# A change to a kernel

A Trainium2 kernel in raw Bass. Each change is traced through the code before it is run; then its result is given, and at the end why.

## The inputs

From the reference program:

~~~python
D_MODEL = 1024
BATCH = 1
SEQ = 1024
DEPTH = 2
RET_HEADS = 4
RET_DK = 128
RET_DV = 256
RET_CHUNK = 128
RET_THETA = 10000.0
DIL_HEADS = 8
DIL_HD = 64
DIL_PAIRS = ((128, 1), (512, 4), (2048, 16))
DIL_BLOCK = 128
ROPE_THETA = 500000.0
ROPE_DIMS = DIL_HD // 4
GDN_HEADS = 8
GDN_DK = 128
GDN_DV = 128
GDN_CHUNK = 64
GDN_CONV = 4
D_FF = 2816
FFN_CONV = 3
DN_ALPHA = (2.0 * DEPTH) ** 0.25
DN_BETA = (8.0 * DEPTH) ** -0.25
EPS = 1e-5
N_EVEN = (DEPTH + 1) // 2
N_ODD = DEPTH // 2
RET_QK_W = RET_HEADS * RET_DK
RET_V_W = RET_HEADS * RET_DV
DIL_W = DIL_HEADS * DIL_HD
EV_IN = 2 * RET_QK_W + 2 * RET_V_W + 3 * DIL_W
EV_MIX = RET_V_W + DIL_W
GDN_W = GDN_HEADS * GDN_DK
OD_IN = 4 * GDN_W + 2 * GDN_HEADS
kernel_name = "hybrid_retention_dilated_gdn_deepnorm"
F32 = jnp.float32
_drawn_inputs = setup_inputs
def setup_inputs(seed: int = 0) -> dict:
    key = jax.random.key(seed)
    ks = jax.random.split(key, 20)
    nrm = lambda kk, shape, scale: jax.random.normal(kk, shape, F32) * scale
    x = nrm(ks[0], (BATCH, SEQ, D_MODEL), 1.0)
    start = jax.random.randint(ks[1], (BATCH, 1), 0, 4096, dtype=jnp.int32)
    positions = start + jnp.arange(SEQ, dtype=jnp.int32)[None, :]
    ev_w_in = nrm(ks[2], (N_EVEN, D_MODEL, EV_IN), D_MODEL ** -0.5)
    ev_w_out = nrm(ks[3], (N_EVEN, EV_MIX, D_MODEL), EV_MIX ** -0.5 * DN_BETA)
    od_w_in = nrm(ks[4], (N_ODD, D_MODEL, OD_IN), D_MODEL ** -0.5)
    od_conv_w = nrm(ks[5], (N_ODD, GDN_CONV, 3 * GDN_W), GDN_CONV ** -0.5)
    od_a_log = jnp.log(jax.random.uniform(ks[6], (N_ODD, GDN_HEADS), F32, 1.0, 16.0))
    dt = jnp.exp(jax.random.uniform(ks[7], (N_ODD, GDN_HEADS), F32, math.log(1e-3), math.log(1e-1)))
    od_dt_bias = dt + jnp.log(-jnp.expm1(-dt))
    od_norm_w = 1.0 + nrm(ks[8], (N_ODD, GDN_DV), 0.02)
    od_w_out = nrm(ks[9], (N_ODD, GDN_W, D_MODEL), GDN_W ** -0.5 * DN_BETA)
    ffn_w_up = nrm(ks[10], (DEPTH, D_MODEL, 2 * D_FF), D_MODEL ** -0.5)
    ffn_conv_w = nrm(ks[11], (DEPTH, FFN_CONV, 2 * D_FF), FFN_CONV ** -0.5)
    ffn_conv_b = nrm(ks[12], (DEPTH, 2 * D_FF), 0.01)
    ffn_w_down = nrm(ks[13], (DEPTH, D_FF, D_MODEL), D_FF ** -0.5 * DN_BETA)
    ln1_g = 1.0 + nrm(ks[14], (DEPTH, D_MODEL), 0.02)
    ln1_b = nrm(ks[15], (DEPTH, D_MODEL), 0.01)
    ln2_g = 1.0 + nrm(ks[16], (DEPTH, D_MODEL), 0.02)
    ln2_b = nrm(ks[17], (DEPTH, D_MODEL), 0.01)
    return {"x": x, "positions": positions, "ev_w_in": ev_w_in, "ev_w_out": ev_w_out,
            "od_w_in": od_w_in, "od_conv_w": od_conv_w, "od_a_log": od_a_log,
            "od_dt_bias": od_dt_bias, "od_norm_w": od_norm_w, "od_w_out": od_w_out,
            "ffn_w_up": ffn_w_up, "ffn_conv_w": ffn_conv_w, "ffn_conv_b": ffn_conv_b,
            "ffn_w_down": ffn_w_down, "ln1_g": ln1_g, "ln1_b": ln1_b,
            "ln2_g": ln2_g, "ln2_b": ln2_b}
def setup_inputs(seed=0):
    import zlib
    import numpy as np
    out = dict(_drawn_inputs(seed))
    spreads = {}
    factors = {'od_norm_w': 24.525, 'ffn_conv_b': 8.0, 'ln1_b': 3.571, 'ln2_b': 3.768}
    for name, (base, spread) in spreads.items():
        noise = np.random.default_rng([zlib.crc32(name.encode()), seed]).standard_normal(out[name].shape)
        drawn = base * np.exp(spread * noise) if base else spread * noise
        out[name] = __import__('jax').numpy.asarray(drawn.astype(out[name].dtype))
    for name, factor in factors.items():
        out[name] = (out[name] * factor).astype(out[name].dtype)
    return out
~~~

## The kernel

This version passes the check below. Parts that the changes do not touch are left out, as marked.

~~~python
from contextlib import ExitStack
import numpy as np
import concourse.bass as bass
import concourse.mybir as mybir
from concourse.alu_op_type import AluOpType as ALU
P = 128
SEQ = 1024
D = 1024
TT = SEQ // P
KD = D // P
NB = 512
HALF_T = TT // 2
# ... lines 13 to 18 left out
EV_MIX = RET_HEADS * RET_DV + DIL_HEADS * DIL_HD
# ... lines 20 to 23 left out
KF = D_FF // P
# ... lines 25 to 34 left out
class Scope:
# ... lines 36 to 38 left out
    def sbuf(self, name, shape, dt=F32, side=None):
        return self.ctx.enter_context(self.nc.sbuf_tensor(f"{self.prefix}_{name}", shape, dt, side=side))
    def psum(self, name, shape, dt=F32):
        return self.ctx.enter_context(self.nc.psum_tensor(f"{self.prefix}_{name}", shape, dt))
    def sem(self, name):
        self.sems.append(self.nc.alloc_semaphore(name=f"{self.prefix}_{name}"))
        return self.sems[-1]
# ... lines 46 to 49 left out
def f32(ap):
    return ap.bitcast(F32)
# ... lines 52 to 57 left out
class Ahead:
    def __init__(self, sc, name, place, cuts, sources, n_in):
        self.place, self.sources = place, sources
# ... lines 61 to 69 left out
    def split_hi(self, act):
        hi, lo, raw = self.place
        for sem in self.w_in[:len(self.sources)]:
            act.wait_ge(sem, 16)
        for cut in self.cuts:
            act.copy(hi[:, cut], raw[:, cut]).then_inc(self.hi_ready, 1)
    def split_lo(self, dve):
        hi, lo, raw = self.place
        for i, cut in enumerate(self.cuts):
            dve.wait_ge(self.hi_ready, i + 1)
            dve.tensor_tensor(lo[:, cut], raw[:, cut], f32(hi[:, cut]), ALU.subtract).then_inc(self.lo_ready, 1)
def project_tokens(nc, name, xhi, xlo, w, n_tiles, out, x_dram=None, beside=None, func=ACT.Copy,
                   stored=None, first=None, places=None):
    with ExitStack() as ctx:
        sc = Scope(nc, ctx, name)
        w_raw = sc.sbuf("w_raw", [P, KD, NB])
# ... lines 86 to 94 left out
        hi_ready = first.hi_ready if first else sc.sem("hi_ready")
        lo_ready = first.lo_ready if first else sc.sem("lo_ready")
# ... lines 97 to 101 left out
        KH = KD // 2
        if x_dram is not None:
            x_raw = sc.sbuf("x_raw", [P, KD, SEQ])
# ... lines 105 to 112 left out
        block = ctx.enter_context(nc.Block())
        @block.sync
        def _(sp):
            def load_w(n, s):
                sp.wait_ge(lo_ready, KD * n + KH * (s + 1))
# ... lines 118 to 120 left out
            def load_x(h, k):
                sp.dma_start(x_raw[:, k, half(h)], x_dram[:, k, half(h)]).then_inc(x_in[h][k], 16)
# ... lines 123 to 137 left out
        def _(act):
# ... lines 139 to 141 left out
            def split_x(h, k):
                act.wait_ge(x_in[h][k], 16)
                act.copy(xhi[:, k, half(h)], x_raw[:, k, half(h)]).then_inc(x_hi_ready, 1)
            def split_hi(n, with_x=False, done=0):
                for k in range(done, KD):
                    if k % KH == 0:
                        act.wait_ge(w_in[k // KH], 16 * n + 16)
                    act.wait_ge(w_used, KD * n + k + 1)
                    act.copy(at(w_hi, k), w_raw[:, k]).then_inc(hi_ready, 1)
                    if with_x:
                        split_x(0, k)
# ... lines 153 to 180 left out
        def _(dve):
            def split_x(h, k):
                dve.wait_ge(x_hi_ready, h * KD + k + 1)
                dve.tensor_tensor(xlo[:, k, half(h)], x_raw[:, k, half(h)], f32(xhi[:, k, half(h)]),
                                  ALU.subtract).then_inc(x_lo_ready, 1)
            def split_lo(n, with_x=False, done=0):
                for k in range(done, KD):
                    dve.wait_ge(hi_ready, KD * n + k + 1)
                    dve.tensor_tensor(at(w_lo, k), w_raw[:, k], f32(at(w_hi, k)), ALU.subtract).then_inc(lo_ready, 1)
                    if with_x:
                        split_x(0, k)
# ... lines 192 to 204 left out
            def _(pool):
                other.run("pool", pool)
        @block.tensor
        def _(pe):
# ... lines 209 to 229 left out
                            other.run("pe_early", pe)
                        if first_tile and h == 0 and k == 2 and other:
                            other.run("pe_between", pe)
            pe.sem_inc(w_used, KD)
# ... lines 234 to 253 stand in the diff
        bank = acc[:].rearrange("p s g (f t) -> p (s g f) t", f=2)
        taps_in = sc.sem("taps_in")
        first_in, first_hi, first_lo = first.w_in[0], first.hi_ready, first.lo_ready
        raw_in = [sc.sem(f"raw_in{s}") for s in range(2)]
# ... lines 258 to 264 stand in the diff
        hi_done, lo_done = sc.sem("hi_done"), sc.sem("lo_done")
        prod_done = sc.sem("prod_done")
        u1_done, u2_done, u3_done, u4_done = (sc.sem(f"u{n}_done") for n in range(1, 5))
        c11_done, c12_done, c21_done, c22_done = (sc.sem(f"c{e}_done") for e in (11, 12, 21, 22))
        tap_done = sc.sem("tap_done")
        tap_added = sc.sem("tap_added")
# ... lines 271 to 276 stand in the diff
        whole_hi, whole_lo = ([place[part].rearrange("p (g k n) -> p g k n", g=2, k=KD) for place in places] for part in range(2))
        def slot(part, i):
            place, at = (places[0], i) if i < 3 else (places[1], i - 3)
            return place[part][:, at * KH * P:(at + 1) * KH * P].rearrange("p (k n) -> p k n", k=KH)
        def source(m, i):
            raw = w_raw[:, m % 2]
            return (raw[:, 0, chunks[0]], sums[:, 1], sums[:, 0], sums[:, 2], raw[:, 0, chunks[1]], sums[:, 3],
                    raw[:, 1, chunks[1]])[i]
        def operand(i):
            def quarter(k, t):
                return [x[:, chunks[k], toks[t]] for x in (xhi, xlo)]
            def difference(n):
                return [x[:, n] for x in (t_hi, t_lo)]
# ... lines 290 to 299 stand in the diff
        @block.sync
        def _(sp):
            def load_raw(j):
                sp.dma_start(w_raw[:, j % 2], w[j]).then_inc(raw_in[j % 2], 16)
            def store_h(j):
                sp.wait_ge(h_done, j + 1)
                sp.dma_start(h_dram[j], h[:, j % 2]).then_inc(h_stored[j % 2], 16)
            load_raw(1)
            sp.dma_start(taps[:], taps_dram).then_inc(taps_in, 16)
            load_raw(2)
            sp.wait_ge(first_lo, 2)
            load_raw(3)
            for m in range(W):
                store_h(m)
                if m + 2 < W:
                    sp.wait_ge(lo_done, ORDER * (m + 1))
                    load_raw(m + 4)
            sp.wait_ge(prod_done, ORDER * (W - 1) + 3)
            following.load(sp)
            store_h(KF - 2)
            store_h(KF - 1)
        @block.tensor
        def _(pe):
            def whole(j, cuts):
                pe.wait_ge(first_lo, j + 1)
                done = {(g, f): 0 for g in range(2) for f in range(2)}
                for n, (g, f, ks) in enumerate(cuts):
# ... lines 327 to 332 left out
                    if n == 1 and j == 1:
                        mm.then_inc(early_done, 1)
                    if n in (len(cuts) - 3, len(cuts) - 1):
                        mm.then_inc(whole_done, 1)
            def product(m, i):
                pe.wait_ge(lo_done, ORDER * m + i + 1)
# ... lines 339 to 357 left out
                if i == 1 and m == 0:
                    pe.wait_ge(t_lo_done, 3 * KH)
                if i == 2 and m == 0:
                    pe.wait_ge(t_lo_done, 4 * KH)
                hi, lo = operand(i)
# ... lines 363 to 367 left out
            whole(1, [(g, 1, range(KH)) for g in range(2)]
                  + [(0, 0, range(KD)), (0, 1, range(KH, KD)), (1, 0, range(KD)), (1, 1, range(KH, KD))])
            for m in range(W):
                for i in range(ORDER):
                    product(m, i)
        @block.scalar
        def _(act):
# ... lines 375 to 392 stand in the diff
                if i in (1, 2, 3, 5):
                    act.wait_ge(sums_done, 4 * m + {2: 1, 1: 2, 3: 3, 5: 4}[i])
                if m > 0:
                    act.wait_ge(prod_done, ORDER * (m - 1) + i + 1)
                else:
                    act.wait_ge(whole_done, 2 if i < 3 else 4)
                act.copy(slot(0, i), source(m, i)).then_inc(hi_done, 1)
            def keep_first(m):
                act.wait_ge(prod_done, ORDER * m + 1)
                if m > 0:
                    act.wait_ge(c11_done, m)
                act.copy(u1[:], result(m, 0)).then_inc(u1_done, 1)
            def last_tap(j, g):
                if j < PLAIN:
                    act.wait_ge(evicted, 2 * j + g + 1)
                elif g == 0:
                    act.wait_ge(c11_done, j - PLAIN + 1)
                    act.wait_ge(c12_done, j - PLAIN + 1)
                else:
                    act.wait_ge(c22_done, j - PLAIN + 1)
                    act.wait_ge(c21_done, j - PLAIN + 1)
                if j > 0:
                    act.wait_ge(h_done, j)
                act.activation(conv[:, g], c[:, g], ACT.Identity, bias=tap(j, g, FFN_CONV),
                               scale=tap(j, g, FFN_CONV - 1)).then_inc(tap_done, 1)
# ... lines 418 to 437 stand in the diff
            for i in range(3, ORDER):
                split_hi(0, i)
            for m in range(W):
                more = m + 1 < W
                keep_first(m)
                if more:
                    split_hi(m + 1, 0)
                silu(m + PLAIN - 1)
# ... lines 446 to 448 left out
                if more:
                    split_hi(m + 1, 4)
                    split_hi(m + 1, 5)
                else:
                    following.split_hi(act)
                last_tap(m + PLAIN, 0)
                if more:
                    split_hi(m + 1, 6)
                last_tap(m + PLAIN, 1)
            silu(LAST)
# ... lines 459 to 483 stand in the diff
                dve.wait_ge(raw_in[m % 2], 16 * (m // 2) + (16 if m % 2 == 0 else 32))
                if m > 0:
                    dve.wait_ge(lo_done, ORDER * (m - 1) + 6)
                else:
                    dve.wait_ge(t_lo_done, 4 * KH)
                dve.tensor_tensor(sums[:, 0], a21, a22, ALU.add).then_inc(sums_done, 1)
                dve.wait_ge(sums_done, 4 * m + 1)
                dve.tensor_tensor(sums[:, 1], sums[:, 0], a11, ALU.subtract).then_inc(sums_done, 1)
                dve.tensor_tensor(sums[:, 2], a11, a21, ALU.subtract).then_inc(sums_done, 1)
                dve.wait_ge(sums_done, 4 * m + 2)
                dve.tensor_tensor(sums[:, 3], a12, sums[:, 1], ALU.subtract).then_inc(sums_done, 1)
            def split_lo(m, i):
                dve.wait_ge(hi_done, ORDER * m + i + 1)
                if i == 5:
                    dve.wait_ge(sums_done, 4 * m + 4)
                dve.tensor_tensor(slot(1, i), source(m, i), f32(slot(0, i)), ALU.subtract).then_inc(lo_done, 1)
            def add_u2(m):
                dve.wait_ge(prod_done, ORDER * m + 2)
# ... lines 502 to 506 left out
            def add_u4(m):
                dve.wait_ge(prod_done, ORDER * m + 3)
# ... lines 509 to 513 left out
            def add_c22(m):
                dve.wait_ge(prod_done, ORDER * m + 4)
                dve.wait_ge(u4_done, m + 1)
                dve.wait_ge(up_done, m + PLAIN)
                dve.tensor_tensor(c[:, 1, toks[1]], result(m, 3), u4[:], ALU.add).then_inc(c22_done, 1)
# ... lines 519 to 522 left out
            def add_c11(m):
                dve.wait_ge(prod_done, ORDER * m + 5)
                dve.wait_ge(gate_done, 2 * (m + PLAIN) - 1)
                dve.tensor_tensor(c[:, 0, toks[0]], result(m, 4), u1[:], ALU.add).then_inc(c11_done, 1)
            def add_c12(m):
                dve.wait_ge(prod_done, ORDER * m + 6)
                dve.tensor_tensor(c[:, 0, toks[1]], result(m, 5), u4[:], ALU.add).then_inc(c12_done, 1)
            def add_c21(m):
                dve.wait_ge(prod_done, ORDER * m + 7)
                dve.wait_ge(u3_done, m + 1)
                dve.tensor_tensor(c[:, 1, toks[0]], result(m, 6), u3[:], ALU.add).then_inc(c21_done, 1)
            def other_taps(j, g):
                dve.wait_ge(tap_done, 2 * j + g + 1)
                dve.scalar_tensor_tensor(out=conv[:, g, 1:SEQ], in0=c[:, g, 0:SEQ - 1], scalar=tap(j, g, 1),
                                         in1=conv[:, g, 1:SEQ], op0=ALU.mult, op1=ALU.add).then_inc(tap_added, 1)
                dve.wait_ge(tap_added, 2 * j + g + 1)
                last = dve.scalar_tensor_tensor(out=conv[:, g, 2:SEQ], in0=c[:, g, 0:SEQ - 2], scalar=tap(j, g, 0),
                                                in1=conv[:, g, 2:SEQ], op0=ALU.mult, op1=ALU.add)
                last.then_inc(gate_done if g == 0 else up_done, 1)
# ... lines 542 to 566 stand in the diff
                j = m + PLAIN
                if more:
                    add_sources(m + 1)
                other_taps(j - 1, 0)
                add_u2(m)
                if more:
                    split_lo(m + 1, 0)
# ... lines 574 to 587 left out
                if more:
                    split_lo(m + 1, 4)
                    split_lo(m + 1, 5)
                add_c21(m)
                if more:
                    split_lo(m + 1, 6)
# ... lines 594 to 618 stand in the diff
        w_hi, w_lo = (part.rearrange("p (s n) -> p s n", s=2) for part in place[:2])
        if a_dram is not None:
            a_raw = sc.sbuf("a_raw", [P, 2, HALF])
            a_in = [sc.sem(f"a_in{s}") for s in range(2)]
        a_hi = sc.sbuf("a_hi", [P, 2, HALF], F32R)
# ... lines 624 to 633 left out
        w_in = first.w_in if first else [sc.sem(f"w_in{s}") for s in range(2)]
# ... lines 635 to 637 left out
        hi_ready = first.hi_ready if first else sc.sem("hi_ready")
        lo_ready = first.lo_ready if first else sc.sem("lo_ready")
# ... lines 640 to 647 left out
        shifted = sc.sem("shifted")
        nmr_done = sc.sem("nmr_done")
        normed = sc.sem("normed")
        scaled = sc.sem("scaled")
# ... lines 652 to 657 stand in the diff
        def sums(t):
            return acc[:, t % HALF_T].rearrange("p b n -> p (b n)")
        def a_part(k, s, hf):
            if a_dram is not None:
                return a_raw[:, s]
            return a[:, ds(k, 1), hf * HALF:(hf + 1) * HALF].rearrange("p a t -> p (a t)")
        def beside(t):
            return t > HALF_T and t % 2 == 1
        def wait_finished(eng, t):
            if beside(t):
                eng.wait_ge(finished[1], (t - HALF_T) // 2 + 1)
            else:
                eng.wait_ge(finished[0], t + 1 if t <= HALF_T else HALF_T + (t - HALF_T) // 2 + 1)
        def turned_ps(t):
            return sums(t).rearrange("p (k t) -> p k t", t=P)
        block = ctx.enter_context(nc.Block())
        @block.sync
        def _(sp):
# ... lines 676 to 678 left out
            def load(step, k, s, hf):
                sp.wait_ge(lo_ready, 2 * step + 2)
                sp.dma_start(w_raw[:, s], w[ds(k, 1)].rearrange("a p n -> (a p) n")).then_inc(w_in[s], 16)
# ... lines 682 to 685 left out
            if a_dram is not None:
                for s in range(2):
                    sp.wait_ge(a_stored[s], 16)
# ... lines 689 to 694 left out
            if a_dram is not None:
                for s in range(2):
                    sp.wait_ge(a_stored[s], 16 * KP)
# ... lines 698 to 714 left out
        def _(act):
            if first:
                for s in range(2):
# ... lines 718 to 720 left out
                    act.copy(a_hi[:, s], a_part(s, s, 0)).then_inc(hi_ready, 1)
            for hf in range(2):
                with act.Fori(1 if first and hf == 0 else 0, KP) as i:
                    for s in range(2):
                        step = hf * k_tiles + 2 * i + s
                        act.wait_ge(step_done, step + 1)
                        if a_dram is not None:
                            act.wait_ge(a_in[s], 16 * (hf * KP + i) + 16)
                        act.copy(a_hi[:, s], a_part(2 * i + s, s, hf)).then_inc(hi_ready, 1)
                        act.wait_ge(w_in[s], 16 * (hf * KP + i) + 16)
                        act.copy(w_hi[:, s], w_raw[:, s]).then_inc(hi_ready, 1)
            if following:
                following.split_hi(act)
            def norm_beside(t):
                act.wait_ge(nmr_done, (t - HALF_T) // 2 + 1)
                act.activation(y[:, t], y[:, t], ACT.Identity, bias=shift[:, (t - HALF_T) // 2], scale=rstd[:, t]).then_inc(normed, 1)
            if hi is None:
                norm_beside(HALF_T + 1)
                norm_beside(HALF_T + 3)
            else:
                for t in range(TT):
                    if t in (2, 4):
# ... lines 743 to 748 stand in the diff
            def products(step, s, hf, opening, last):
                if first and opening and hf == 0:
                    pe.wait_ge(lo_ready, 7)
                else:
                    pe.wait_ge(lo_ready, 2 * step + 6)
                for t in range(HALF_T):
# ... lines 755 to 774 left out
            if hi is not None:
                for t in range(TT):
                    wait_finished(pe, t)
                    if t < HALF_T:
# ... lines 779 to 784 stand in the diff
        @block.vector
        def _(dve):
            dve.sem_inc(lo_ready, 4)
            dve.memset(power[:], -0.5).then_inc(power_set, 1)
            def split_lo(hf, k, s):
                step = hf * k_tiles + k
                dve.wait_ge(hi_ready, 2 * step + 1)
                dve.tensor_tensor(a_lo[:, s], a_part(k, s, hf), f32(a_hi[:, s]), ALU.subtract).then_inc(lo_ready, 1)
                dve.wait_ge(hi_ready, 2 * step + 2)
                dve.tensor_tensor(w_lo[:, s], w_raw[:, s], f32(w_hi[:, s]), ALU.subtract).then_inc(lo_ready, 1)
            def add_resid(t):
                hf = t // HALF_T
                if t % HALF_T < HALF_T - 1:
                    dve.wait_ge(tile_done, (HALF_T - 1) * hf + t % HALF_T + 1)
# ... lines 799 to 808 left out
            def centre(t):
                dve.wait_ge(moments, t + 1)
                dve.scalar_tensor_tensor(out=y[:, t], in0=y[:, t], scalar=mean_var[:, t, 0:1], in1=gain_b[:],
                                         op0=ALU.subtract, op1=ALU.mult).then_inc(centred, 1)
            def finish(t):
                dve.wait_ge(centred, t + 1 if t <= HALF_T else HALF_T + (t - HALF_T) // 2 + 1)
# ... lines 815 to 817 left out
            def turned_lo(t):
                if hi is not None:
                    tok = slice(t * P, (t + 1) * P)
                    dve.wait_ge(hi_copied, t + 1)
                    dve.tensor_tensor(lo[:, :, tok], turned_ps(t), f32(hi[:, :, tok]), ALU.subtract).then_inc(lo_copied, 1)
            if first:
                for s in range(2):
                    dve.wait_ge(hi_ready, s + 3)
                    dve.tensor_tensor(a_lo[:, s], a_part(s, s, 0), f32(a_hi[:, s]), ALU.subtract).then_inc(lo_ready, 1)
# ... lines 827 to 861 left out
        def _(pool):
            pool.wait_ge(power_set, 1)
            for t in range(TT):
# ... lines 865 to 868 left out
                if beside(t):
                    pool.wait_ge(rstd_ready, 2 * t + 2)
                    pool.tensor_tensor(shift[:, (t - HALF_T) // 2], mean_var[:, t, 0:1], rstd[:, t], ALU.mult).then_inc(shifted, 1)
                    pool.wait_ge(shifted, (t - HALF_T) // 2 + 1)
# ... lines 873 to 947 left out
    return mask.astype(np.float32), np.concatenate([xi, zeta], 1).astype(np.float32), [float(x) for x in np.exp(P * lg)]
# ... lines 949 to 967 left out
        sc = Scope(nc, ctx, "ret")
# ... lines 969 to 987 left out
        bank = sc.psum("bank", [P, 8, NB])
# ... lines 989 to 1018 left out
        block = ctx.enter_context(nc.Block())
        @block.sync
        def _(sp):
            sp.dma_start(mask[:], mask_dram).then_inc(consts_in, 16)
            sp.dma_start(factor[:], factor_dram).then_inc(consts_in, 16)
            def load_qk(n, s):
                sp.dma_start(qk[:, s], hp[ds(n * P, P), 0:2 * W]).then_inc(qk_in[s], 16)
                sp.dma_start(small[:, s], hp[ds(n * P, P), B0:B0 + NBH * DIL_HD]).then_inc(qk_in[s], 16)
            def load_vg(n, s):
                sp.dma_start(vg[:, s], hp[ds(n * P, P), V0:V0 + 2 * H * RET_DV]).then_inc(vg_in[s], 16)
            def body(n, s):
                sp.wait_ge(o_done, n + 1)
                sp.wait_ge(gate_ready, n + 1)
                load_vg(n + 1, 1 - s)
            load_qk(0, 0)
            load_qk(1, 1)
            load_vg(0, 0)
            with sp.Fori(0, TT // 2 - 1) as i:
                for s in range(2):
                    body(2 * i + s, s)
            body(TT - 2, 0)
# ... lines 1040 to 1235 left out
def dilated(nc, hp, masks, ident, parts, q_t, k_t, a):
# ... lines 1237 to 1241 left out
    with ExitStack() as ctx:
        sc = Scope(nc, ctx, "dil")
# ... lines 1244 to 1255 left out
        top = sc.sbuf("top", [P, 2, H])
        weight = sc.sbuf("weight", [P, 2, 3, H])
        inverse = sc.sbuf("inverse", [P, 2, H, 1])
        bank = sc.psum("bank", [P, 8, NB])
# ... lines 1260 to 1290 left out
        block = ctx.enter_context(nc.Block())
# ... lines 1292 to 1433 left out
        def _(dve):
# ... lines 1435 to 1452 left out
            def differences(t):
                peaks = gathered[:, :, t, :, PEAK]
                if t == 0:
                    dve.wait_ge(gather_in[0], 16)
                    dve.wait_ge(gather_in[1], 16)
                if t == 2:
                    dve.wait_ge(gather_in[2], 16)
                dve.wait_ge(o_copied, 2 * (TILE0 + t) + 2)
                dve.wait_ge(peak_copied, TILE0 + t + 1)
                dve.tensor_tensor(top[:, t % 2], peaks[:, 0], peaks[:, 1], ALU.max).then_inc(topped, 1)
                dve.wait_ge(topped, 2 * t + 1)
                dve.tensor_tensor(top[:, t % 2], top[:, t % 2], peaks[:, 2], ALU.max).then_inc(topped, 1)
                dve.wait_ge(topped, 2 * t + 2)
                if t > 1:
                    dve.wait_ge(scaled, t - 1)
                dve.tensor_tensor(weight[:, t % 2], peaks, top[:, t % 2].unsqueeze(1).broadcast_to([P, 3, H]), ALU.subtract
                                  ).then_inc(diff, 1)
            def sums(t):
# ... lines 1471 to 1507 left out
        def _(pool):
            for u in range(TILE0):
                if u > 1:
                    pool.wait_ge(scores_done, 2 * u - 2)
                pool.tensor_copy(q_u[:, u % 2], branch_columns(q_t, *units[u])).then_inc(packed, 1)
                pool.tensor_copy(k_u[:, u % 3], branch_columns(k_t, *units[u])).then_inc(packed, 1)
            for t in range(TT):
                pool.wait_ge(weighed, t + 1)
                pool.tensor_tensor(gathered[:, :, t], gathered[:, :, t],
                                   weight[:, t % 2].unsqueeze(3).broadcast_to([P, 3, H, DIL_OUT]), ALU.mult).then_inc(scaled, 1)
                pool.wait_ge(inverted, t + 1)
                pool.tensor_tensor(y[:, t], total[:, t % 2, :, 0:DIL_HD], inverse[:, t % 2].broadcast_to([P, H, DIL_HD]),
                                   ALU.mult).then_inc(y_done, 1)
def conv_tokens(nc, name, xhi, xlo, w, taps_dram, ident, n_tiles, feat, out, sumsq, first, place, following):
    QK, Q = 2 * GDN_HEADS, GDN_HEADS
    with ExitStack() as ctx:
        sc = Scope(nc, ctx, name)
        w_raw = sc.sbuf("w_raw", [P, 2, KD, P])
        w_hi, w_lo = (part.rearrange("p (s k n) -> p s k n", s=2, k=KD) for part in place[:2])
        conv = sc.sbuf("conv", [P, 2, SEQ])
# ... lines 1528 to 1532 left out
        taps_in = sc.sem("taps_in")
# ... lines 1534 to 1544 left out
        block = ctx.enter_context(nc.Block())
# ... lines 1546 to 1548 left out
        def _(sp):
            sp.dma_start(taps[:], taps_dram).then_inc(taps_in, 16)
            for j in range(2, n_tiles):
                sp.wait_ge(lo_ready, j - 1)
                sp.dma_start(w_raw[:, j % 2], w[j]).then_inc(w_in[j % 2], 16)
                if j == 3:
                    following.load(sp)
                if 0 <= j - 3 < QK:
                    sp.wait_ge(silu_done, j - 2)
                    sp.dma_start(feat[j - 3], conv[:, (j - 3) % 2]).then_inc(feat_stored[(j - 3) % 2], 16)
            for s in range(2):
                sp.wait_ge(feat_stored[s], 16 * (QK // 2))
# ... lines 1561 to 1588 left out
        def _(act):
            def split_hi(j):
                act.wait_ge(w_in[j % 2], 16 * (j // 2) + 16)
                if j > 1:
                    act.wait_ge(prod_done, j - 1)
                act.copy(w_hi[:, j % 2], w_raw[:, j % 2]).then_inc(hi_ready, 1)
# ... lines 1595 to 1627 left out
        def _(dve):
            def split_lo(j):
                dve.wait_ge(hi_ready, j + 1)
                dve.tensor_tensor(w_lo[:, j % 2], w_raw[:, j % 2], f32(w_hi[:, j % 2]), ALU.subtract).then_inc(lo_ready, 1)
            dve.wait_ge(taps_in, 16)
            for j in range(n_tiles):
                s = j % 2
                dve.wait_ge(tap_done, j + 1)
                for back in range(1, GDN_CONV):
                    if back > 1:
                        dve.wait_ge(tap_added, 2 * j + back - 1)
                    dve.scalar_tensor_tensor(out=conv[:, s, back:SEQ], in0=acc[:, s, 0:SEQ - back],
                                             scalar=tap(j, GDN_CONV - 1 - back), in1=conv[:, s, back:SEQ],
                                             op0=ALU.mult, op1=ALU.add
                                             ).then_inc(tap_added if back < GDN_CONV - 1 else acc_free, 1)
                if j + 2 < n_tiles:
                    split_lo(j + 2)
                elif j + 2 == n_tiles:
                    following.split_lo(dve)
def project_decay(sc, lent, xhi, xlo, w_dram, a_log, dt_bias, upper, ident, gates, sumsq, gc_rows):
    H = GDN_HEADS
    beta, g, gc, exp_rest, exp_all, c, cc, k_len, q_eps = gates
    w_raw = sc.sbuf("w_raw", [P, KD, 2 * H])
# ... lines 1651 to 1661 left out
    sums, whole = (lent[1][:, i * TT * H:(i + 1) * TT * H] for i in range(2))
# ... lines 1663 to 1698 left out
    def split_hi(act):
        act.wait_ge(loaded, 48)
        act.copy(w_hi[:], w_raw[:]).then_inc(split, 1)
# ... lines 1702 to 1724 left out
    def split_lo(dve):
        dve.wait_ge(split, 1)
        dve.tensor_tensor(w_lo[:], w_raw[:], f32(w_hi[:]), ALU.subtract).then_inc(split, 1)
# ... lines 1728 to 1772 left out
BLK = P // 2
def delta_constants():
# ... lines 1775 to 1777 left out
    first = -((r // 2 == j // 2) & (r < j)).astype(np.float32)
# ... lines 1779 to 1784 left out
def delta_rule(nc, feat, kv, gc_rows, gate_dram, norm_w, first_dram, joins_dram, upper, ident, gates, gate_stored, a, following):
# ... lines 1786 to 1791 left out
    with ExitStack() as ctx:
        sc = Scope(nc, ctx, "gdn")
# ... lines 1794 to 1819 left out
        hidden = sc.sbuf("hidden", [P, P])
        first = sc.sbuf("first", [P, 2, BLK])
# ... lines 1822 to 1826 left out
        bank = sc.psum("bank", [P, 8, NB])
# ... lines 1828 to 1858 left out
        block = ctx.enter_context(nc.Block())
# ... lines 1860 to 2242 left out
        def _(pool):
            def cut_decay(m):
# ... lines 2245 to 2248 left out
                pool.tensor_tensor(decay[:], gc_row[:, m % 2], heads(hidden[:]), ALU.add).then_inc(decay_cut, 1)
            def diagonals(m):
                if m > 0:
                    pool.wait_ge(start_done, m)
                pool.tensor_tensor(first_c[:], heads(first[:, 0]), per_head(cc[:, m], BLK), ALU.mult).then_inc(diag_done, 1)
                pool.tensor_tensor(unit_c[:], heads(first[:, 1]), per_head(c[:, m], BLK), ALU.mult).then_inc(diag_done, 1)
# ... lines 2255 to 2325 left out
def build(nc, t, out):
# ... lines 2327 to 2334 left out
    hidden = dram("hidden", [KF, P, SEQ])
    x1, x2, x3 = (dram(f"x{i}", [SEQ, D]) for i in (1, 2, 3))
# ... lines 2337 to 2339 left out
        sc = Scope(nc, ctx, name)
        return [sc.sbuf(part, [P, KD, SEQ], F32R, side="right") for part in ("hi", "lo")]
    def weight_place(ctx, name):
        with ExitStack() as shared:
            raw = Scope(nc, shared, name).sbuf("raw", [P, 2 * D], side="right")
        sc = Scope(nc, ctx, name)
        lo, hi = (sc.sbuf(part, [P, 2 * D], F32R, side="right") for part in ("lo", "hi"))
        return [hi, lo, raw]
    def first_rows(top, name, w, place):
        return Ahead(top, name, place, 2, [k_rows(w)[s] for s in range(2)], 2)
    def first_up(top, name, w, place):
        return Ahead(top, name, place, 1, [w[0].rearrange("p g k n -> p (g k n)")], 1)
    with ExitStack() as top_ctx:
        top = Scope(nc, top_ctx, "top")
# ... lines 2354 to 2357 left out
        gate_stored = [top.sem(f"gate_stored{s}") for s in range(2)]
        h_stored = [[top.sem(f"h{layer}_stored{s}") for s in range(2)] for layer in range(2)]
        ident = top.sbuf("ident", [P, P])
# ... lines 2361 to 2363 left out
        with ExitStack() as x_ctx:
            with ExitStack() as ctx:
                with ExitStack() as inner:
# ... lines 2367 to 2373 left out
                    mixed = Scope(nc, ctx, "even").sbuf("mixed", [P, EV_MIX // P, SEQ])
                    turned_ctx = ctx.enter_context(ExitStack())
                    dil = Scope(nc, turned_ctx, "even_dil")
                    dil_q, dil_k = (dil.sbuf(name, [P, DIL_HEADS // 2, SEQ]) for name in ("q", "k"))
                    _, _, chunk_decay = retention_constants()
                    retention(nc, hp, t["ret_mask"], t["ret_factor"], chunk_decay, ident, cos, sin, mixed, dil_q, dil_k)
                dilated(nc, hp, t["dil_masks"], ident, parts, dil_q, dil_k, mixed)
                turned_ctx.close()
                one, two = weight_place(places_ctx, "one"), weight_place(places_ctx, "two")
# ... lines 2383 to 2391 stand in the diff
            place.sbuf("rest_of_h", [P, KF - 2 * KD, SEQ])
            qkv_first = Ahead(top, "odd_qkv", one, 2, [t["od_w_qkv"][j].rearrange("p k n -> p (k n)") for j in range(2)], 2)
            gate_first = Ahead(top, "odd_gate", two, KD // 2,
                               [t["od_w_gate"][0, :, 0:KD // 2].rearrange("p k n -> p (k n)")], 2)
            project_out(nc, "ffn0_down", None, KF, k_rows(t["ffn_down0"]), x1, t["ln2_g"][0:1], t["ln2_b"][0:1],
                        ident, x2, x2_hi, x2_lo, place=two, first=down_first, following=qkv_first,
                        a_dram=hidden, a_stored=h_stored[0])
            conv_tokens(nc, "odd_qkv", x2_hi, x2_lo, t["od_w_qkv"], t["od_taps"], ident, 3 * GDN_W // P, feat, kv, sumsq,
# ... lines 2400 to 2405 left out
        one = weight_place(top_ctx, "three")
        out_first = first_rows(top, "odd_out", t["od_w_out"], one)
        with ExitStack() as next_h_ctx:
            with ExitStack() as x_ctx:
                with ExitStack() as ctx:
                    mixed = Scope(nc, ctx, "odd").sbuf("mixed", [P, KD, SEQ])
                    delta_rule(nc, feat, kv, gc_rows, gate, t["od_norm_w"], t["delta_first"], t["delta_joins"], upper, ident,
                               gates, gate_stored, mixed, out_first)
                    two = weight_place(next_h_ctx, "four")
# ... lines 2415 to 2423 stand in the diff
    with ExitStack() as ctx:
        loaded = Scope(nc, ctx, "const").sem("loaded")
        block = ctx.enter_context(nc.Block())
        @block.sync
        def _(sp):
            for dst, src in pairs:
                sp.dma_start(dst[:], src).then_inc(loaded, 16)
            sp.wait_ge(loaded, 16 * len(pairs))
# ... lines 2432 to 2474 left out
~~~

## The check

Each version is built for the chip and then run in the instruction-level simulator with its race detector on. The run must end, and the outputs must be finite and agree with the reference within bounds. A version can fail by a data race, a semaphore race, a deadlock, NaN or inf, wrong values, a read of memory that it has not written, or a refusal by the build. The simulator fills memory that was never written with NaN and refuses most reads of bytes that still belong to an earlier tile.

## Change 1, to the kernel above

~~~diff
--- before.py
+++ after.py
@@ -234,20 +234,19 @@
             products(0, True)
             with pe.Fori(1, n_tiles) as n:
                 products(n, False)
-def ffn_up(nc, name, xhi, xlo, w, taps_dram, h_dram, h_stored, first, places, following):
+def ffn_up(nc, name, xhi, xlo, x_raw, w_raw, w, taps_dram, h_dram, h_stored, first, places, following):
     KH = KD // 2
     PLAIN = 2
     ORDER = 7
     LAST = KF - 1
     with ExitStack() as ctx:
         sc = Scope(nc, ctx, name)
-        w_raw = sc.sbuf("w_raw", [P, 2, 2, KD, P])
-        sums = sc.sbuf("sums", [P, 4, KH, P])
+        if w_raw is None:
+            w_raw = sc.sbuf("w_raw", [P, 2, 2, KD, P])
+        c, conv, h = (x_raw[:, 2 * n:2 * n + 2] for n in range(3))
+        sums = x_raw[:, 6:8].rearrange("p a (k n) -> p (a k) n", n=P).rearrange("p (i k) n -> p i k n", k=KH)
         t_hi = sc.sbuf("t_hi", [P, 3, KH, HALF], F32R)
         t_lo = sc.sbuf("t_lo", [P, 3, KH, HALF], F32R)
-        c = sc.sbuf("c", [P, 2, SEQ])
-        conv = sc.sbuf("conv", [P, 2, SEQ])
-        h = sc.sbuf("h", [P, 2, SEQ])
         u1, u2, u3, u4 = (sc.sbuf(f"u{n}", [P, HALF]) for n in range(1, 5))
         taps = sc.sbuf("taps", [P, KF, 2, FFN_CONV + 1])
         acc = sc.psum("acc", [P, 2, 2, SEQ])
@@ -258,7 +257,6 @@
         whole_done = sc.sem("whole_done")
         early_done = sc.sem("early_done")
         evicted = sc.sem("evicted")
-        x_summed = sc.sem("x_summed")
         t_summed = sc.sem("t_summed")
         t_hi_done, t_lo_done = sc.sem("t_hi_done"), sc.sem("t_lo_done")
         sums_done = sc.sem("sums_done")
@@ -271,6 +269,7 @@
         gate_done = sc.sem("gate_done")
         up_done = sc.sem("up_done")
         h_done = sc.sem("h_done")
+        SUMMED = (1, 2, 3)
         W = KF - PLAIN
         toks = [slice(0, HALF), slice(HALF, SEQ)]
         chunks = [slice(0, KH), slice(KH, KD)]
@@ -290,10 +289,8 @@
             return (quarter(0, 0), difference(0), quarter(0, 1), difference(1), quarter(1, 0), quarter(1, 1), difference(2))[i]
         def result(m, i):
             return bank[:, (ORDER * m + i) % 8]
-        def pieces(k):
-            if k % 2 == 0:
-                return [sums[:, n].rearrange("p k n -> p (k n)") for n in range(4)]
-            return [h[:, n // 2, toks[n % 2]] for n in range(4)]
+        def piece(n, k):
+            return x_raw[:, (KH + k, k, k, KH + k)[n], toks[(1, 0, 1, 0)[n]]]
         def tap(j, part, n):
             return taps[:, j, part, n:n + 1]
         block = ctx.enter_context(nc.Block())
@@ -375,18 +372,20 @@
             def evict(j):
                 for g in range(2):
                     act.wait_ge(whole_done, 2 * j + g + 1)
-                    if j > 0:
+                    if j == 0:
+                        act.wait_ge(t_lo_done, 4 * KH)
+                    else:
                         if g == 0:
                             act.wait_ge(gate_done, 2 * j - 1)
                         else:
                             act.wait_ge(up_done, j)
                     act.copy(c[:, g], acc[:, j, g]).then_inc(evicted, 1)
             def differences_hi(k, n):
-                act.wait_ge(t_summed, 3 * k + 3)
-                act.copy(t_hi[:, n, k], pieces(k)[n + 1]).then_inc(t_hi_done, 1)
+                act.wait_ge(t_summed, 4 * k + SUMMED[n])
+                act.copy(t_hi[:, n, k], piece((2, 1, 3)[n], k)).then_inc(t_hi_done, 1)
             def first_difference_hi(k):
-                act.wait_ge(t_summed, 3 * KH + k + 1)
-                act.copy(xhi[:, k, toks[1]], pieces(k)[1]).then_inc(t_hi_done, 1)
+                act.wait_ge(t_summed, 4 * k + 4)
+                act.copy(xhi[:, k, toks[1]], piece(0, k)).then_inc(t_hi_done, 1)
             def split_hi(m, i):
                 if i == 0:
                     act.wait_ge(raw_in[m % 2], 16 * (m // 2) + (16 if m % 2 == 0 else 32))
@@ -418,20 +417,23 @@
             def silu(j):
                 act.wait_ge(gate_done, 2 * j + 1)
                 act.activation(conv[:, 0], conv[:, 0], ACT.Silu).then_inc(gate_done, 1)
-            act.wait_ge(raw_in[1], 16)
-            act.copy(whole_hi[1], w_raw[:, 1]).then_inc(first_hi, 1)
-            act.wait_ge(taps_in, 16)
             for k in range(KH):
                 for n in range(3):
                     differences_hi(k, n)
+                if k == 1:
+                    act.wait_ge(raw_in[1], 16)
+                    act.copy(whole_hi[1], w_raw[:, 1]).then_inc(first_hi, 1)
+            act.wait_ge(taps_in, 16)
+            act.wait_ge(early_done, 1)
+            for k in range(KH):
+                first_difference_hi(k)
             evict(0)
+            split_hi(0, 0)
             for g in range(2):
                 last_tap(0, g)
+            for i in range(1, 3):
+                split_hi(0, i)
             silu(0)
-            for k in range(KH):
-                first_difference_hi(k)
-            for i in range(3):
-                split_hi(0, i)
             evict(1)
             for g in range(2):
                 last_tap(1, g)
@@ -459,25 +461,22 @@
         @block.vector
         def _(dve):
             def differences(k):
-                dve.wait_ge(x_summed, 4 * k + 4)
-                f22, f11, f12, f21 = pieces(k)
+                f22, f11, f12, f21 = (piece(n, k) for n in range(4))
                 dve.tensor_tensor(f12, f22, f12, ALU.subtract).then_inc(t_summed, 1)
-                dve.wait_ge(t_summed, 3 * k + 1)
+                dve.wait_ge(t_summed, 4 * k + 1)
                 dve.tensor_tensor(f11, f12, f11, ALU.add).then_inc(t_summed, 1)
-                dve.wait_ge(t_summed, 3 * k + 2)
+                dve.wait_ge(t_summed, 4 * k + 2)
                 dve.tensor_tensor(f21, f21, f11, ALU.subtract).then_inc(t_summed, 1)
+                dve.tensor_tensor(f22, f22, f11, ALU.subtract).then_inc(t_summed, 1)
             def differences_lo(k):
-                dve.wait_ge(t_summed, 3 * k + 3)
                 for n in range(3):
+                    dve.wait_ge(t_summed, 4 * k + SUMMED[n])
                     dve.wait_ge(t_hi_done, 3 * k + n + 1)
-                    dve.tensor_tensor(t_lo[:, n, k], pieces(k)[n + 1], f32(t_hi[:, n, k]), ALU.subtract).then_inc(t_lo_done, 1)
-            def first_difference(k):
-                dve.wait_ge(x_summed, 4 * KH + 2 * k + 2)
-                _, f11, f12, _ = pieces(k)
-                dve.tensor_tensor(f11, f12, f11, ALU.subtract).then_inc(t_summed, 1)
+                    dve.tensor_tensor(t_lo[:, n, k], piece((2, 1, 3)[n], k), f32(t_hi[:, n, k]), ALU.subtract
+                                      ).then_inc(t_lo_done, 1)
             def first_difference_lo(k):
                 dve.wait_ge(t_hi_done, 3 * KH + k + 1)
-                dve.tensor_tensor(xlo[:, k, toks[1]], pieces(k)[1], f32(xhi[:, k, toks[1]]), ALU.subtract).then_inc(t_lo_done, 1)
+                dve.tensor_tensor(xlo[:, k, toks[1]], piece(0, k), f32(xhi[:, k, toks[1]]), ALU.subtract).then_inc(t_lo_done, 1)
             def add_sources(m):
                 raw = w_raw[:, m % 2]
                 a11, a12, a21, a22 = raw[:, 0, chunks[0]], raw[:, 0, chunks[1]], raw[:, 1, chunks[0]], raw[:, 1, chunks[1]]
@@ -542,25 +541,28 @@
             def gate_up(j):
                 dve.wait_ge(gate_done, 2 * j + 2)
                 dve.wait_ge(up_done, j + 1)
-                if j < PLAIN:
-                    dve.wait_ge(t_lo_done, 4 * KH)
-                else:
+                if j >= PLAIN:
                     dve.wait_ge(h_stored[j % 2], 16 * (j // 2))
                 dve.tensor_tensor(h[:, j % 2], conv[:, 0], conv[:, 1], ALU.mult).then_inc(h_done, 1)
-            dve.wait_ge(first_hi, 2)
-            dve.tensor_tensor(whole_lo[1], w_raw[:, 1], f32(whole_hi[1]), ALU.subtract).then_inc(first_lo, 1)
+            differences(0)
+            for k in range(1, KH):
+                differences(k)
+                differences_lo(k - 1)
+                if k == 2:
+                    dve.wait_ge(first_hi, 2)
+                    dve.tensor_tensor(whole_lo[1], w_raw[:, 1], f32(whole_hi[1]), ALU.subtract).then_inc(first_lo, 1)
+            differences_lo(KH - 1)
+            for k in range(KH):
+                first_difference_lo(k)
             dve.wait_ge(taps_in, 16)
-            for k in range(KH):
-                differences(k)
-                differences_lo(k)
+            split_lo(0, 0)
+            add_sources(0)
+            for i in range(1, 3):
+                split_lo(0, i)
             for g in range(2):
                 other_taps(0, g)
-            for k in range(KH):
-                first_difference(k)
-                first_difference_lo(k)
             gate_up(0)
-            add_sources(0)
-            for i in range(ORDER):
+            for i in range(3, ORDER):
                 split_lo(0, i)
             for m in range(W):
                 more = m + 1 < W
@@ -594,25 +596,8 @@
             for g in range(2):
                 other_taps(LAST, g)
             gate_up(LAST)
-        @block.gpsimd
-        def _(pool):
-            def join_x(k, quarters):
-                for n, (kh, t) in quarters:
-                    pool.tensor_tensor(pieces(k)[n], f32(xhi[:, kh * KH + k, toks[t]]), f32(xlo[:, kh * KH + k, toks[t]]), ALU.add
-                                       ).then_inc(x_summed, 1)
-            for k in range(KH):
-                if k > 1:
-                    pool.wait_ge(t_lo_done, 3 * (k - 1))
-                join_x(k, ((0, (1, 1)), (1, (0, 0)), (2, (0, 1)), (3, (1, 0))))
-            pool.wait_ge(early_done, 1)
-            for k in range(KH):
-                if k < 2:
-                    pool.wait_ge(t_lo_done, 3 * (k + 3))
-                else:
-                    pool.wait_ge(t_lo_done, 3 * KH + k - 1)
-                join_x(k, ((1, (0, 0)), (2, (0, 1))))
 def project_out(nc, name, a, k_tiles, w, resid, gain, bias, ident, out, hi=None, lo=None, place=None,
-                first=None, following=None, a_dram=None, a_stored=None):
+                first=None, following=None, a_dram=None, a_stored=None, raw=None):
     with ExitStack() as ctx:
         sc = Scope(nc, ctx, name)
         w_raw = sc.sbuf("w_raw", [P, 2, D])
@@ -652,6 +637,7 @@
         turned = sc.sem("turned")
         hi_copied = sc.sem("hi_copied")
         lo_copied = sc.sem("lo_copied")
+        raw_copied = sc.sem("raw_copied")
         stored = sc.sem("stored")
         KP = k_tiles // 2
         PEELED = 8
@@ -743,6 +729,8 @@
                         norm_beside(HALF_T + t - 1)
                     act.wait_ge(turned, t + 1)
                     act.copy(hi[:, :, t * P:(t + 1) * P], turned_ps(t)).then_inc(hi_copied, 1)
+                    if raw is not None:
+                        act.copy(raw[:, :, t * P:(t + 1) * P], turned_ps(t)).then_inc(raw_copied, 1)
         @block.tensor
         def _(pe):
             pe.sem_inc(step_done, 2)
@@ -779,6 +767,8 @@
                         pe.wait_ge(summed, HALF_T + t + 1)
                     else:
                         pe.wait_ge(lo_copied, t - HALF_T + 1)
+                        if raw is not None:
+                            pe.wait_ge(raw_copied, t - HALF_T + 1)
                     for k in range(KD):
                         mm = pe.transpose(turned_ps(t)[:, k], y[:, t, k * P:(k + 1) * P], ident[:])
                     mm.then_inc(turned, 1)
@@ -2383,9 +2373,11 @@
                 up_first = first_up(top, "ffn0_up", t["ffn_up0"], two)
                 hi, lo = split_operand(x_ctx, "ffn0_x")
                 project_out(nc, "even_out", mixed, EV_MIX // P, k_rows(t["ev_w_out"]), t["x"],
-                            t["ln1_g"][0:1], t["ln1_b"][0:1], ident, x1, hi, lo, place=one, following=up_first)
-            down_first = first_rows(top, "ffn0_down", t["ffn_down0"], two)
-            ffn_up(nc, "ffn0_up", hi, lo, t["ffn_up0"], t["ffn_taps0"], hidden, h_stored[0], up_first, (two, one), down_first)
+                            t["ln1_g"][0:1], t["ln1_b"][0:1], ident, x1, hi, lo, place=one, following=up_first,
+                            raw=mixed[:, 0:KD])
+                down_first = first_rows(top, "ffn0_down", t["ffn_down0"], two)
+                w_raw = mixed[:, KD:].rearrange("p a (b n) -> p (a b) n", n=P).rearrange("p (s g k) n -> p s g k n", s=2, g=2)
+                ffn_up(nc, "ffn0_up", hi, lo, mixed[:, 0:KD], w_raw, t["ffn_up0"], t["ffn_taps0"], hidden, h_stored[0], up_first, (two, one), down_first)
         with ExitStack() as x2_ctx:
             place = Scope(nc, x2_ctx, "odd_x")
             x2_hi, x2_lo = (place.sbuf(part, [P, KD, SEQ], F32R) for part in ("hi", "lo"))
@@ -2415,9 +2407,9 @@
                     up_first = first_up(top, "ffn1_up", t["ffn_up1"], two)
                     hi, lo = split_operand(x_ctx, "ffn1_x")
                     project_out(nc, "odd_out", mixed, KD, k_rows(t["od_w_out"]), x2, t["ln1_g"][1:2], t["ln1_b"][1:2],
-                                ident, x3, hi, lo, place=one, first=out_first, following=up_first)
-                down_first = first_rows(top, "ffn1_down", t["ffn_down1"], two)
-                ffn_up(nc, "ffn1_up", hi, lo, t["ffn_up1"], t["ffn_taps1"], hidden, h_stored[1], up_first, (two, one), down_first)
+                                ident, x3, hi, lo, place=one, first=out_first, following=up_first, raw=mixed[:])
+                    down_first = first_rows(top, "ffn1_down", t["ffn_down1"], two)
+                    ffn_up(nc, "ffn1_up", hi, lo, mixed[:], None, t["ffn_up1"], t["ffn_taps1"], hidden, h_stored[1], up_first, (two, one), down_first)
             project_out(nc, "ffn1_down", None, KF, k_rows(t["ffn_down1"]), x3, t["ln2_g"][1:2], t["ln2_b"][1:2],
                         ident, out, place=two, first=down_first, a_dram=hidden, a_stored=h_stored[1])
 def load_constants(nc, pairs):
~~~

### Trace

Step 1. Hunks in order.
- `ffn_up` gains `x_raw` and `w_raw`. `c`, `conv`, `h` and `sums` become views of `x_raw` chunks 0:2, 2:4, 4:6 and 6:8.
- `x_summed` goes and `SUMMED = (1, 2, 3)` comes.
- `pieces(k)` becomes `piece(n, k)`, quarters of `x_raw`.
- ACT: `evict(0)` gets a `t_lo_done` wait. `differences_hi` reads `piece((2, 1, 3)[n], k)`, `first_difference_hi` reads `piece(0, k)`, and the prologue order moves.
- DVE: `differences` gains a fourth operation. `differences_lo` uses the same index tuple, `first_difference` goes, `gate_up` loses a wait, and the prologue moves.
- The gpsimd block goes. `early_done` is now awaited by ACT.
- `project_out` gains `raw`, an extra ACT copy out of `turned_ps(t)`, `raw_copied`, and a PE wait on it.
- `build`: `mixed` outlives `project_out` and is lent to both `ffn_up` calls. For ffn0, `w_raw` is `mixed[:, KD:]`.

Step 2. Shapes and space. `EV_MIX // P` is 12, so `mixed[:, KD:]` is 4 x 1024 = 4096 floats, and `[2, 2, 8, 128]` is 4096. `x_raw[:, 6:8]` is 2048 floats, split as 16 x 128 and then 4 x 4 x 128, which fits `sums`. In ffn0 the lent 48 KiB replaces `c`, `conv`, `h` (24), `sums` (8) and `w_raw` (16). In ffn1 32 KiB replaces 32 KiB. There is no growth.

Step 3. Who writes `x_raw` before DVE reads it? `act.copy(raw[:, :, t * P:(t + 1) * P], turned_ps(t))` runs for t = 0..7 and covers all 1024 tokens of 8 chunks. `raw` is also the operand `a`. PE transposes come after all its products in program order, and those products waited on `lo_ready`, so the last `a_part` read precedes `turned` = 1. The overwrite is ordered.

Step 4. The extra copy reads PSUM. ACT increments `hi_copied` and then starts the raw copy. DVE's `turned_lo(t)` waits `hi_copied` >= t + 1 and reads the same `turned_ps(t)`. Nothing orders these two reads. The Trainium skill's PSUM page says that even a ScalarE read against a VectorE read of one bank and quadrant collides. On silicon this is a hazard. Both accesses are reads, however, so a detector that follows conflicting bytes sees no write among them. PE's rewrite of the bank for t + 4 waits on both `lo_copied` and `raw_copied`, so the write side is closed. This stays an open risk of B.

Step 5. Arithmetic of the differences. `piece(n, k)` gives n=0: chunk KH+k, second half (b22); n=1: chunk k, first half (b11); n=2: chunk k, second half (b12); n=3: chunk KH+k, first half (b21). DVE then runs:
- `f12` = b22 - b12
- `f11` = b22 - b12 + b11
- `f21` = b21 - f11
- `f22` = b22 - f11 = b12 - b11

The fourth gives what the removed `first_difference` gave, `f12 - f11` on fresh values. So `piece(0, k)` is the right source for `xhi[:, k, toks[1]]`.

Step 6. Which result lands in which `t_hi` slot? The old line copied `pieces(k)[n + 1]`: slot 0 = f11 (b22 - b12 + b11), slot 1 = f12 (b22 - b12), slot 2 = f21. The new tuple `(2, 1, 3)[n]` gives slot 0 = f12, slot 1 = f11, slot 2 = f21. Slots 0 and 1 are exchanged, and `t_lo` follows the same exchange. Does a reader exchange them back? `difference(n)` returns `[x[:, n] for x in (t_hi, t_lo)]`, outside every hunk. The tuple in `operand` stands as context: `(quarter(0, 0), difference(0), quarter(0, 1), difference(1), ...)`. `source` is untouched as well: i = 1 is `sums[:, 1]` = a21 + a22 - a11, and i = 3 is `sums[:, 2]` = a11 - a21.

Step 7. Are both pairings needed as they were? Products by i:
- 0: a11 b11
- 1: (a21 + a22 - a11) with slot 0
- 2: (a21 + a22)(b12 - b11)
- 3: (a11 - a21) with slot 1
- 4: a12 b21
- 5: (a12 - sums1) b22
- 6: a22 with f21

This is the seven-product form in which i = 1 needs b22 - b12 + b11 and i = 3 needs b22 - b12. After the change i = 1 takes b22 - b12 and i = 3 takes b22 - b12 + b11. Product 1 loses (a21 + a22 - a11) b11, and product 3 gains (a11 - a21) b11. Take the gate half's second-token quarter, `c[:, 0, toks[1]]` = `result(m, 5)` + `u4`. `u4` is built from `result(m, 2)` and, by the omitted lines of this form, the i = 1 product. The missing term has the size of an ordinary product and nothing cancels it. It touches every tile m = 0..W-1, twenty of 22 feature tiles, in both layers. The values are finite and plainly wrong.

Step 8. Semaphore order of the prologue. k = 0: `t_summed` reaches 4, and slot waits are 1, 2, 3. k = 3: waits are 13, 14, 15, and `first_difference_hi(3)` waits 16. `t_hi_done` counts 3k + n + 1 in ACT's program order, then 13..16. These match. The fourth operation reads `f11` after the wait at 4k + 2 and rewrites `f22`, whose first reader finished by 4k + 1.

Step 9. Deadlock? `early_done` needs `whole(1)`, which needs `first_lo` = 2. DVE gives that after k == 2, once `first_hi` = 2, which ACT gives after its k == 1 copies. Those need `t_summed` = 7, already issued before. ACT's wait on `early_done` then resolves. `split_hi(0, 0)` waits `whole_done` 2, and DVE's `add_sources(0)` follows `split_lo(0, 0)`. ACT's `split_hi(0, 1)` waits `sums_done` 2, which is reachable. `evict(1)` waits `gate_done` 1 and `up_done` 1, both from `other_taps(0, g)`. The chain moves.

Step 10. Aliases inside `x_raw`. `c` is written by `evict(0)` after `t_lo_done` 16. `conv` and `h` are written later. `sums` is written after `dve.wait_ge(t_lo_done, 4 * KH)`. Every quarter's last reader is then complete. The `xhi` overwrite waits on `early_done`, after the first-half chunks of the second tokens were used by PE.

Step 11. `h` now lies at bytes 16 to 24 KiB of the lent region, and its last DRAM store may still be in flight when `ffn1_down` allocates there. The deciding loads and waits of `project_out` are partly left out, so nothing is claimed from them.

Step 12. Weighing. The exchanged slots 0 and 1 are certain on every schedule and spoil both layers' FFN. The unordered ACT and DVE reads of one PSUM bank come earlier in time, but involve no write. The forecast is that the run ends with finite, wrong outputs, with a reported race as the second possibility.

Verdict before the run: it gives wrong values (chance of passing: 4 in 100).

### Result

The version failed with a data race.

~~~text
PsumBankConflict: PSUM bank conflict (core 0): DVE READ(even_out_acc) and the earlier Activation READ(even_out_acc) both use PSUM bank 0, partitions 0-31, and nothing orders them: the earlier instruction is Activation instruction #513 and engine DVE is only synchronized with Activation instructions through #512.
Prior Instruction I-4614 : ACT TensorCopy out=[dt.float32@even_mixed_set:[[12288, 128], [1024, 8], [1, 128]]] in=[dt.float32@even_out_acc_set:[[4096, 128], [1, 1024]]]  update:S[even_out_raw_copied]++1
Current Instruction I-5284 : DVE TensorTensor wait:S[even_out_hi_copied]>=1 out=[dt.float32r@ffn0_x_lo_set:[[8192, 128], [1024, 8], [1, 128]]] in=[dt.float32@even_out_acc_set:[[4096, 128], [1, 1024]], dt.float32@ffn0_x_hi_set:[[8192, 128], [1024, 8], [1, 128]]] op=AluOpType.subtract  update:S[even_out_lo_copied]++1
~~~

## Trying a fix

Step 4: ACT #513 (I-4614) reads `even_out_acc` for `raw`; DVE I-5284 waits only `even_out_hi_copied` >= 1, reaching #512. DVE must also await `raw_copied`; this covers `odd_out` too. Steps 6 and 7 found exchanged slots: `operand` must pair i = 1 with slot 1, i = 3 with slot 0.

~~~diff
--- before.py
+++ after.py
@@ -287,5 +287,5 @@
             def difference(n):
                 return [x[:, n] for x in (t_hi, t_lo)]
-            return (quarter(0, 0), difference(0), quarter(0, 1), difference(1), quarter(1, 0), quarter(1, 1), difference(2))[i]
+            return (quarter(0, 0), difference(1), quarter(0, 1), difference(0), quarter(1, 0), quarter(1, 1), difference(2))[i]
         def result(m, i):
             return bank[:, (ORDER * m + i) % 8]
@@ -810,4 +810,6 @@
                     tok = slice(t * P, (t + 1) * P)
                     dve.wait_ge(hi_copied, t + 1)
+                    if raw is not None:
+                        dve.wait_ge(raw_copied, t + 1)
                     dve.tensor_tensor(lo[:, :, tok], turned_ps(t), f32(hi[:, :, tok]), ALU.subtract).then_inc(lo_copied, 1)
             if first:
~~~

ACT's raw copy waits on nothing new, so `raw_copied` reaches t + 1 and DVE reads the bank afterwards, without a cycle. `product(0, 1)` waits `t_lo_done` 12, so both slots are ready when read. No space is added. What remains is a fault hidden so far, chiefly the last stores of `h` from their new place against the next `project_out`, whose allocations are partly left out. A pass is more likely than not. Chance of passing: 73 in 100.

The patched version passed the check.

The run confirms that with both mends the check passes; neither was run alone, so the exchange of slots stays an argument from the lines, and the patched version was not run on a chip. The wait cures the PSUM fault: DVE's read of a tile now follows ACT's second. It gives up only their overlap, which was the conflict. PE's own `raw_copied` wait is now implied by `lo_copied`. The operand line is one mend for both `ffn_up` calls.

## Why change 1 failed

The deciding rule is that two engines may not use one bank and quadrant unordered, read against read included; the Trainium skill's PSUM page states it. In the passing kernel ACT's only copy of a tile preceded `hi_copied`, and ACT's next copy went to the next tile's banks.

For the slots the rule is that each product of the seven-product form takes its own two factors, so slots may be exchanged only if `operand` is exchanged with them.

A chip is exposed too: the page measured ScalarE-read against VectorE-read in one bank and quadrant as raising `PSUM_COLLISION`, with mostly wrong data in colliding readers. This kernel on a chip: not run.

The trace in hindsight. Step 4 found the exact pair and its missing order, then discounted it: "a detector that follows conflicting bytes sees no write among them". That was assumed. The PSUM rule that the step itself cites goes by bank and quadrant, reads included, and so does the check. Comparing `hi_copied`, incremented before the raw copy, with DVE's only wait for ACT in `turned_lo` settles the conflict before any run.

Step 12 repeated the error by ranking the pair as merely possible. The missing order stands on every schedule and is met in `project_out`, before `ffn_up`.

Steps 6 and 7 find the exchange on the printed lines: `(2, 1, 3)[n]` exchanges slots 0 and 1 while `operand` and `source` stay put. The lines that build `u4` are left out, so its part in step 7 is inferred from the seven-product form. The run of the change stopped before their values were compared, and the patched version mends both faults at once, so the exchange alone was not run. The counts in steps 8 and 9 hold on recount.

To carry over. When a change adds a second PSUM read on one engine after the increment that releases another engine's read of that tile, check that something orders the two reads. Unordered reads by two engines in one bank and quadrant conflict as a write would.
